# A change to a kernel

A Trainium2 kernel in raw Bass. Each change is traced through the code before it is run; then its result is given, and at the end why.

## The inputs

From the reference program:

~~~python
D_MODEL = 1024
BATCH = 1
SEQ = 512
DEPTH = 1
MEM_LEN = 256
HG_HEADS = 4
HG_KEY_DIM = 128
HG_VAL_DIM = 128
HG_KW = HG_HEADS * HG_KEY_DIM
HG_VW = HG_HEADS * HG_VAL_DIM
HG_CHUNK = 64
ATT_Q_HEADS = 8
ATT_KV_HEADS = 2
ATT_GROUP = ATT_Q_HEADS // ATT_KV_HEADS
ATT_HEAD_DIM = 64
ATT_QW = ATT_Q_HEADS * ATT_HEAD_DIM
ATT_KVW = ATT_KV_HEADS * ATT_HEAD_DIM
WINDOW = 128
ATT_BLOCK = 128
ROPE_THETA = 500000.0
ROT_DIM = ATT_HEAD_DIM // 4
MEM_HEADS = 4
MEM_HEAD_DIM = D_MODEL // MEM_HEADS
D_FF = 2816
CONV_WIDTH = 3
NORM_EPS = 1e-6
IN_SPLITS = (HG_KW, HG_KW, HG_KW, HG_VW, HG_VW, ATT_QW, ATT_KVW, ATT_KVW, D_MODEL, D_MODEL)
IN_COLS = sum(IN_SPLITS)
SPLIT_IDX = [int(c) for c in np.cumsum(IN_SPLITS)[:-1]]
CHUNK = 64
Q_BLOCK = 128
EPS = 1e-6
MLA_HEADS = 8
MLA_NOPE = 64
MLA_ROPE = 32
MLA_V = 64
MLA_Q_RANK = 384
MLA_KV_RANK = 256
ROPE_BASE = 10000.0
MLA_WIDTH = MLA_HEADS * MLA_V
DSA_HEADS = 8
DSA_HEAD_DIM = 64
DSA_WIDTH = DSA_HEADS * DSA_HEAD_DIM
def setup_inputs(seed=0):
    out = dict(first_inputs(seed))
    for name, value in second_inputs(seed + 1).items():
        if name != "x":
            out[name + "_2"] = value
    return out
def setup_inputs(seed=0):
    import zlib
    import numpy as np
    out = dict(_drawn_inputs(seed))
    spreads = {}
    factors = {'norm_mix': 4.625,
     'lower_bounds': 3.299,
     'hg_norm': 6.87,
     'attn_sink': 8.0,
     'norm_mem': 8.0,
     'norm_mem_kv': 8.0,
     'norm_ffn': 3.68,
     'conv_b': 8.0,
     'final_norm': 2.766,
     'norm_g_2': 4.432,
     'g_q_lat_2': 8.0,
     'g_kv_lat_2': 8.0}
    for name, (base, spread) in spreads.items():
        noise = np.random.default_rng([zlib.crc32(name.encode()), seed]).standard_normal(out[name].shape)
        drawn = base * np.exp(spread * noise) if base else spread * noise
        out[name] = __import__('jax').numpy.asarray(drawn.astype(out[name].dtype))
    for name, factor in factors.items():
        out[name] = (out[name] * factor).astype(out[name].dtype)
    return out
~~~

## The kernel

This version passes the check below. Parts that the changes do not touch are left out, as marked.

~~~python
from contextlib import ExitStack
import numpy as np
import concourse.bass as bass
from concourse import mybir
F32, F32R, I32 = mybir.dt.float32, mybir.dt.float32r, mybir.dt.int32
ACT = mybir.ActivationFunctionType
ALU = mybir.AluOpType
AX = mybir.AxisListType
P = 128
S = 512
ST = S // P
D = 1024
DC = D // P
MEM = 256
EPS = 1e-6
# ... lines 16 to 18 left out
HG_HEADS = 4
# ... lines 20 to 22 left out
LQ = LEVELS * HALF
# ... lines 24 to 40 left out
BLK = 8
# ... lines 42 to 49 left out
RAW_AT, TURN_AT = [0, 1, 3, 5], [2, 4, 6, 7]
MIX = [1, 1, 1, 0] * (DC // 2)
# ... lines 52 to 59 stand in the diff
    ("q_idx", [1] * 2), ("w_idx", [1]), ("k_idx", [1]), ("w_turn", [0]), ("q_lat", [1] * 3), ("c_kv", [1] * 2),
    ("k_rope", [1]), ("z_a", [1] * 4), ("uq", [1, 0] * 3), ("ukv_k", [1, 0] * 2), ("ukv_v", [1, 0, 0, 0] * 2),
# ... lines 62 to 64 left out
FIRST, ENDS = {}, []
_slots = 0
for _name, _need in STREAM:
    FIRST[_name] = len(ENDS)
# ... lines 69 to 72 left out
def running(table):
    at, n = {}, 0
    for name, count in table:
        at[name] = n
        n += count
    return at, n
SPLIT, _ = running([("mix", DC), ("rec", 4), ("att", 4), ("merged", DC), ("memory", DC), ("mem", DC),
                    ("mem_out", DC), ("ffn", DC), ("hidden", FC), ("mix2", DC), ("q_lat", 3),
                    ("c_kv", 2), ("y_a", 4), ("y_b", 4), ("merged2", DC)])
NORMS = ["mix", "memory", "mem", "ffn", "final", "mix2", "q_lat", "c_kv", "out"]
CHUNKS = {n: {"q_lat": 3, "c_kv": 2}.get(n, DC) for n in NORMS}
SQUARE, _ = running([(n, CHUNKS[n]) for n in NORMS])
ADDED, _ = running([(n, CHUNKS[n] - 1) for n in NORMS])
# ... lines 86 to 91 stand in the diff
def causal(i):
    return 0, i + 1
# ... lines 94 to 123 left out
AT_R, COLS_R = running(CONST_R)
AT_A, COLS_A = running(CONST_A)
AT_D, COLS_D = running(CONST_D)
def build(nc, stream, xT, memT, pos, vecs, ident_d, const_r, const_a, const_d, sink_d, relb_d, gvec, x1_d, outT):
    with ExitStack() as ctx:
        def sem(name):
            return ctx.enter_context(nc.semaphore(name))
        top = [1152]
        def place(name, shape, dt=F32, at=None):
            size = 4 * int(np.prod(shape[1:]))
            off = -(-top[0] // 32) * 32 if at is None else at
            assert off + size <= 229344, (name, off + size)
            if at is None:
                top[0] = off + size
            return nc.alloc_sbuf_tensor_at(name, shape, dt, offset=off)
        hT0 = top[0]
        hT = place("hT", [P, DC, S])
        nH = place("nH", [P, DC, S], F32R)
        nL = place("nL", [P, DC, S], F32R)
        ring = place("ring", [P, RAW, BLK * P])
        wH = place("wH", [P, SPL, BLK * P], F32R)
        wL = place("wL", [P, SPL, BLK * P], F32R)
# ... lines 146 to 152 stand in the diff
        nt = place("nt", [P, 2, S])
        sgb = place("sgb", [P, 2, S])
# ... lines 155 to 157 left out
        sinks = place("sinks", [P, 8])
        tick = place("tick", [P, 2])
# ... lines 160 to 172 stand in the diff
        gla0 = top[0]
        lf = place("lf", [P, 2, S])
        lftH = place("lftH", [P, 2, ST, P], F32R)
        lftL = place("lftL", [P, 2, ST, P], F32R)
        landing = place("landing", [P, COLS_R], at=top[0])
        E = place("E", [P, 2, 4, S])
        X = place("X", [P, 2, 2, LEVELS * P])
# ... lines 180 to 182 left out
        top[0] = gla0
        recH = place("recH", [P, 4, S], F32R)
        recL = place("recL", [P, 4, S], F32R)
        attH = place("attH", [P, 4, S], F32R)
        attL = place("attL", [P, 4, S], F32R)
# ... lines 188 to 196 stand in the diff
        mgL = place("mgL", [P, DC, S], F32R, at=wx0)
        top[0] = OVER
        memx = place("memx", [P, DC, MEM])
# ... lines 200 to 211 left out
        top[0] = OVER
        aH = place("aH", [P, FC, S], F32R)
        aL = place("aL", [P, FC, S], F32R)
# ... lines 215 to 220 stand in the diff
        wtok = place("wtok", [P, ST, IDX_HEADS])
        gv = place("gv", [8, TOEP])
# ... lines 223 to 231 left out
        top[0] = late0
        qlat = place("qlat", [P, 3, S])
# ... lines 234 to 240 left out
        top[0] = d0
# ... lines 242 to 246 left out
        za = place("za", [P, 4, S])
# ... lines 248 to 251 left out
        top[0] = b0
# ... lines 253 to 256 left out
        top[0] = d0
# ... lines 258 to 260 left out
        mtD = place("mtD", [P, DC, S])
        sgD = place("sgD", [P, 2, S])
# ... lines 263 to 267 left out
        def bank(b):
            return pair[b // 2][:, S * (b % 2):S * (b % 2) + S]
        def vcol(name, c):
            i = VEC[name] + c
            return vec[:, i:i + 1]
# ... lines 273 to 278 left out
        landed = [sem(f"landed{i}") for i in range(RAW)]
        high_done = sem("high_done")
        split_done = sem("split_done")
# ... lines 282 to 292 stand in the diff
            sem(n) for n in ("sq_made", "sq_added", "sum_done", "std_made", "r_made"))
        v_turned = sem("v_turned")
        nt_made, nh_made, nl_made = sem("nt_made"), sem("nh_made"), sem("nl_made")
        sg_made = sem("sg_made")
        x1_made, y_made = sem("x1_made"), sem("y_made")
        rot_done, rot_used, rotated = sem("rot_done"), sem("rot_used"), sem("rotated")
        f_made, lf_made, lf_turned, lh_made, lft_made, zero_one = (
            sem(n) for n in ("f_made", "lf_made", "lf_turned", "lh_made", "lft_made", "zero_one"))
# ... lines 301 to 306 left out
        a_sc, a_max, a_neg, a_exp, a_prob, a_turn, a_pt, a_pv = (
            sem("a_" + n) for n in ("sc", "max", "neg", "exp", "prob", "turn", "pt", "pv"))
        t_sc, t_relu, t_acc = sem("t_sc"), sem("t_relu"), sem("t_acc")
        gv_done, gv_out = sem("gv_done"), sem("gv_out")
        def out_of_bank(eng, g):
            eng.wait_ge(freed[g % 2], g // 2 + 1)
        block = ctx.enter_context(nc.Block())
# ... lines 314 to 320 stand in the diff
            with sp.Fori(0, SLOTS // RAW - 1) as n:
                for r in range(RAW):
                    sp.wait_ge(split_done, RAW * n + r + 1)
                    sp.dma_start(ring[:, r, :], slots[n + 1, r]).then_inc(landed[r], 16)
        @block.gpsimd
        def _(pool):
            pool.memset(ones[:, :], 1.0).then_inc(ones_set, 1)
# ... lines 328 to 344 left out
        def _(pe):
            mm = nc.tensor.matmul
            n_slot, n_phase = [0], [0]
            def barrier():
                n_phase[0] += 1
                pe.drain().then_inc(phase, 1)
                pe.wait_ge(phase, 3 * n_phase[0])
            def norm_sum(name, width=S):
                pe.wait_ge(sq_added, ADDED[name] + CHUNKS[name] - 1)
                if NORMS.index(name):
                    pe.wait_ge(std_made, NORMS.index(name))
                mm(bank(7)[:, :width], ones[:, :], sums[:, :width], start=True, stop=True).then_inc(sum_done, 1)
# ... lines 357 to 373 left out
            def project(stage, c0, n, xs, width=S, inputs=None):
                for c in range(c0, c0 + n):
                    out = open_bank(FIRST[stage] + c)[:, :width]
                    for k, x in enumerate(xs):
# ... lines 378 to 381 left out
                        last = three(out, weight(r, k % BLK), x, k == 0, k == len(xs) - 1)
                        if k % BLK == BLK - 1 or k == len(xs) - 1:
                            last.then_inc(multiplied, 1)
            def turn_chunk(stage, raw, at, k, tiles=ST):
                out_of_bank(pe, FIRST[stage] + raw)
                out = open_bank(FIRST[stage] + at)
                for t in range(tiles):
                    cs = slice(P * t, P * t + P)
                    last = nc.tensor.transpose(out[:, cs], vraw[:, k % 2, cs], ident[:, :])
                last.then_inc(v_turned, 1)
# ... lines 392 to 397 left out
            def halves(stage, first, n_slots, k_n, xs, then=None):
                for s in range(n_slots):
                    g = FIRST[stage] + first(s)
                    r = open_slot()
                    for half in range(2):
# ... lines 403 to 408 stand in the diff
            def rotate(name, n, src, raw, perm):
                m = ROTATE[name] + n
                out_of_bank(pe, raw)
                if m >= 2:
                    pe.wait_ge(rot_used, m - 1)
                mm(bank(2 + m % 2), perm, src, start=True, stop=True).then_inc(rot_done, 1)
            def head_step(h, j):
                if j < 4:
                    project(f"head{h}", j, 1, n_parts, inputs="mix" if h + j == 0 else None)
                else:
                    turn_chunk(f"head{h}", 3, 4, TURNED[f"head{h}"])
            def recurrence(beside):
# ... lines 421 to 466 left out
                def cross_scores(h):
# ... lines 468 to 473 left out
                    for j in range(ST):
# ... lines 475 to 478 left out
                        last = mm(out[:, far], E[:, b, 3, cs], E[:, b, 2, far], start=True, stop=True)
                    last.then_inc(cross_done, 1)
                def output(h):
                    pe.wait_ge(cross_out, h + 1)
                    pe.wait_ge(s_made, ST * (h + 1))
                    pe.wait_ge(exp_done, UNITS * (h + 1) + (2 if h + 1 < HG_HEADS else 0))
                    for j in range(ST):
# ... lines 486 to 493 stand in the diff
                    cross_scores(h)
# ... lines 495 to 563 left out
            def mix_step(stage, k, branch):
# ... lines 565 to 567 left out
                half = k % 4 - 2
# ... lines 569 to 572 left out
                for i in range(4):
                    last = three(out, weight(r, 4 * half + i), branch[i], i == 0, i == 3)
# ... lines 575 to 578 left out
            n_parts = parts(nH, nL, DC)
            pe.wait_ge(ones_set, 2)
            norm_sum("mix")
            pe.wait_ge(ld_a, 48)
            for j in range(5):
# ... lines 584 to 598 stand in the diff
            rotate("first", 4, ka[:, :], FIRST["k_a"], c_a("perm", 0, P))
# ... lines 600 to 603 left out
            def window_value(h, t, bk):
                rows = slice(64 * (h // 4), 64 * (h // 4) + 64)
                return va[:, t, rows], rows
            rec, att = parts(recH, recL, 4), parts(attH, attL, 4)
            def rec_beside(x):
# ... lines 609 to 619 stand in the diff
                stage, k0 = f"mem{h}", TURNED[f"mem{h}"]
# ... lines 621 to 644 left out
            attention("memory", mem_terms, mem_value, mx, mPT, mem_beside)
            project("mem_o", 0, DC, parts(moH, moL, DC), inputs="mem_out")
            norm_sum("ffn")
# ... lines 648 to 655 stand in the diff
            turn_chunk("w_idx", 0, FIRST["w_turn"] - FIRST["w_idx"], TURNED["w_idx"])
            pe.wait_ge(ld_d, 32)
            rows = slice(0, REL_BUCKETS)
            mm(bank(4)[0:8, :], relb[:, :], c_d("onehot", 0, S)[rows, :], start=True, stop=True)
# ... lines 660 to 671 stand in the diff
                    pe.wait_ge(t_relu, n - 1)
                mm(bank(2 + n % 2)[:, :P * (i + 1)], qi[:, h // 4, P * i:P * i + P], kiz[:, h % 4, :P * (i + 1)],
# ... lines 674 to 691 left out
            def dsa_products(x):
# ... lines 693 to 695 left out
                elif stage is not None:
                    project(stage, j, 1, n_parts)
# ... lines 698 to 710 stand in the diff
        @block.scalar
        def _(act):
            A = nc.scalar.activation
            n_phase = [0]
            def barrier():
                n_phase[0] += 1
                act.drain().then_inc(phase, 1)
# ... lines 718 to 724 stand in the diff
                A(dst, b if cols is None else cols(b), ACT.Copy, scale=scale).then_inc(free, 1)
            def squares(name, x, ready, width=S):
                for c in range(CHUNKS[name]):
                    a = ADDED[name] + c - 1
                    ready(c)
                    if c and a >= 2:
                        act.wait_ge(sq_added, a - 1)
                    A(sq[:, a % 2, :width] if c else sums[:, :width], x[:, c, :], ACT.Square).then_inc(sq_made, 1)
            def deviation(name, width=S):
                i = NORMS.index(name)
                act.wait_ge(sum_done, i + 1)
                if i:
                    act.wait_ge(r_made, i)
                A(std[:, :width], bank(7)[:, :width], ACT.Sqrt, scale=1.0 / (P * CHUNKS[name]), bias=EPS).then_inc(std_made, 1)
            def norm(name, x, ready):
                squares(name, x, ready)
                deviation(name)
            def raw_out(stage, at, k, width=S):
                copy_out(stage, at, vraw[:, k % 2, :width], lambda b: b[:, :width])
            def turned_out(stage, at, k, dst, width=S, scale=1.0, few=P):
                act.wait_ge(v_turned, k + 1)
                copy_out(stage, at, dst, lambda b: b[:, :width].rearrange("p (t k) -> p t k", k=P)[:, :, :few], scale)
# ... lines 747 to 756 left out
            def highs(name, dst, chunks, width=S):
                for c in range(chunks):
                    high(name, c, dst[:, c, :], width)
            def sigmoids(stage, chunks):
                for c in chunks:
                    b, _ = product(stage, c)
                    y = SILU[stage] + c
                    if c >= 2:
                        out_of_bank(act, FIRST[stage] + c - 2)
                    A(sgb[:, y % 2, :], b, ACT.Sigmoid).then_inc(sg_made, 1)
# ... lines 767 to 780 left out
            def recurrence(beside):
# ... lines 782 to 788 left out
                def decays(n, width):
# ... lines 790 to 794 left out
                    for b in range(2):
                        last = A(E[:, n % 2, 2 * b:2 * b + 2, :width], two[1 + b][:, :, :width], ACT.Exp)
                    last.then_inc(exp_done, 1)
                def cross_copies(h):
# ... lines 799 to 801 left out
                    for j in range(ST):
                        for a, b in ((0, P * j), (P * j + P, S)):
                            if b > a:
                                last = A(Sg[:, j, a:b], bank(2 + j)[:, a:b], ACT.Copy)
# ... lines 806 to 813 stand in the diff
                    cross_copies(h)
                    decays(n + 2, LQ)
                    beside(h, 1)
# ... lines 817 to 867 left out
            def mix_out(stage, k, sg, before=None):
                if k % 4 < 2:
                    c, ring = 2 * (k // 4) + k % 4, sg.shape[1]
                    y = 4 * (c // 2) + 2 + c % 2
                    if c >= ring:
                        out_of_bank(act, FIRST[stage] + y - 2 * ring)
                    elif before is not None:
                        out_of_bank(act, FIRST[before] + y + 2 * (DC - ring))
                    bk, free = product(stage, k)
                    A(sg[:, c % ring, :], bk, ACT.Sigmoid).then_inc(free, 1)
# ... lines 878 to 884 left out
                    high(name, c, dst[:, c, :])
# ... lines 886 to 919 stand in the diff
            barrier()
            act.dma_start(memx[:, :, :], memT).then_inc(ld_mem, 16)
            squares("memory", memx, lambda c: act.wait_ge(ld_mem, 16), MEM)
# ... lines 923 to 954 left out
            for j in range(FC):
# ... lines 956 to 959 left out
                if j >= 2:
                    out_of_bank(act, FIRST["up"] + 2 * (j - 2) + 1)
                A(sgb[:, j % 2, :], cv[:, j % 2, :], ACT.Sigmoid).then_inc(fsg_made, 1)
# ... lines 963 to 974 stand in the diff
            copy_out("k_idx", 0, ki[:, :])
            turned_out("w_turn", 0, TURNED["w_idx"], wtok[:, :, :], scale=IDXW_SCALE, few=IDX_HEADS)
            act.wait_ge(gv_done, 1)
            A(gv[:, :S], bank(4)[0:8, :], ACT.Copy).then_inc(gv_out, 1)
            A(gv[:, S:], bank(5)[0:8, :TOEP - S], ACT.Copy).then_inc(gv_out, 1)
            act.wait_ge(gv_out, 2)
# ... lines 981 to 996 stand in the diff
                if n >= 2:
                    act.wait_ge(t_acc, n - 1)
                A(rl[:, n % 2, :w], bank(2 + n % 2)[:, :w], ACT.Relu, scale=IDX_SCALE).then_inc(t_relu, 1)
# ... lines 1000 to 1020 left out
            barrier()
            act.wait_ge(st_gvec, 16)
            def load_bias(h, done):
# ... lines 1024 to 1035 stand in the diff
            merge("b_mix", sgD, mg2H, "merged2", "a_mix")
            norm("out", hT, residual("out2"))
            for c in range(DC):
                act.wait_ge(y_made, c + 1)
                act.dma_start(outT[:, c, :], hT[:, c, :]).then_inc(st_out, 16)
            act.wait_ge(st_out, 16 * DC)
        @block.vector
        def _(dve):
            V = nc.vector
            n_phase, n_own = [0], [0]
            def barrier():
                n_phase[0] += 1
                dve.drain().then_inc(phase, 1)
                dve.wait_ge(phase, 3 * n_phase[0])
            def own(ins):
                n_own[0] += 1
                ins.then_inc(dve_own, 1)
                dve.wait_ge(dve_own, n_own[0])
            def product(stage, c):
                g = FIRST[stage] + c
                dve.wait_ge(multiplied, ENDS[g])
                return bank(g % 2), freed[g % 2]
            def open_split(name, c, width=S):
                k = SPLIT[name] + c
                if k >= 2:
                    dve.wait_ge(nl_made, k - 1)
                return nt[:, k % 2, :width]
            def low(name, c, hi, lo, width=S):
                k = SPLIT[name] + c
                dve.wait_ge(nh_made, k + 1)
                V.tensor_tensor(lo[:, c, :], nt[:, k % 2, :width], hi[:, c, :].bitcast(F32),
                                ALU.subtract).then_inc(nl_made, 1)
            def accumulate(name, c, width=S):
                a = ADDED[name] + c - 1
                dve.wait_ge(sq_made, SQUARE[name] + c + 1)
                if a:
                    dve.wait_ge(sq_added, a)
                V.tensor_tensor(sums[:, :width], sums[:, :width], sq[:, a % 2, :width], ALU.add).then_inc(sq_added, 1)
# ... lines 1074 to 1076 left out
            def inverse(name, width=S):
                i = NORMS.index(name)
                dve.wait_ge(std_made, i + 1)
                V.reciprocal(rstd[:, :width], std[:, :width]).then_inc(r_made, 1)
                dve.wait_ge(r_made, i + 1)
            def normed(out, x, gain, c, width=S):
                return V.scalar_tensor_tensor(out=out, in0=x[:, c, :], scalar=vcol(gain, c), in1=rstd[:, :width],
                                              op0=ALU.mult, op1=ALU.mult)
            def norm(name, x, gain, hi, lo, width=S):
                chunks = CHUNKS[name]
                for c in range(chunks):
                    normed(open_split(name, c, width), x, gain, c, width).then_inc(nt_made, 1)
                    if c:
                        low(name, c - 1, hi, lo, width)
                low(name, chunks - 1, hi, lo, width)
            def silu(stage, chunks, dst, scale=None):
                for c in chunks:
                    dve.wait_ge(sg_made, SILU[stage] + c + 1)
                    b, free = product(stage, c)
                    sg = sgb[:, (SILU[stage] + c) % 2, :]
                    if scale is None:
                        V.tensor_tensor(dst[:, c, :], b, sg, ALU.mult).then_inc(free, 1)
                    else:
                        V.scalar_tensor_tensor(out=dst[:, c, :], in0=b, scalar=scale, in1=sg,
                                               op0=ALU.mult, op1=ALU.mult).then_inc(free, 1)
# ... lines 1102 to 1109 left out
            def residual(stage, name):
                for c in range(DC):
                    b, free = product(stage, c)
                    V.tensor_tensor(hT[:, c, :], b, hT[:, c, :], ALU.add).then_inc(free, 1)
                    if c >= 2:
                        accumulate(name, c - 1)
                accumulate(name, DC - 1)
# ... lines 1117 to 1133 left out
            def recurrence():
# ... lines 1135 to 1191 left out
                def queries(h):
                    dve.wait_ge(sg_made, SILU["q_r"] + h + 1)
                    b, free = product(f"head{h}", 2)
                    V.scalar_tensor_tensor(out=qT[:, h, :], in0=b, scalar=HG_SCALE, in1=sgb[:, h % 2, :],
                                           op0=ALU.mult, op1=ALU.mult).then_inc(free, 1)
# ... lines 1197 to 1200 left out
                    tile(h, 0)
                forget(0)
# ... lines 1203 to 1208 stand in the diff
                    select(h, 0)
                    tile(h, 2)
                    if more:
                        forget(h + 1)
                    select(h, 1)
                    tile(h, 3)
# ... lines 1215 to 1221 stand in the diff
                for h in range(HG_HEADS):
                    dve.wait_ge(o_std, h + 1)
                    own(V.reciprocal(E[:, 0, h, :], E[:, 0, h, :]))
                    V.scalar_tensor_tensor(out=qT[:, h, :], in0=qT[:, h, :], scalar=vcol("hg_norm", h), in1=E[:, 0, h, :],
                                           op0=ALU.mult, op1=ALU.mult).then_inc(o_norm, 1)
            def rotary_angles():
                dve.wait_ge(ld_pos, 16)
# ... lines 1229 to 1300 left out
            def mix_pair(stage, p, sg, use):
                for c in (2 * p, 2 * p + 1):
                    out_of_bank(dve, FIRST[stage] + 4 * p + c % 2)
                    src, free = product(stage, 4 * p + 2 + c % 2)
                    use(c, src, sg[:, c % sg.shape[1], :], free)
            def first_branch(stage, p, sg, mt):
                mix_pair(stage, p, sg, lambda c, src, g, free:
                         V.tensor_tensor(mt[:, c, :], src, g, ALU.mult).then_inc(free, 1))
# ... lines 1309 to 1320 left out
            accumulate_all("mix")
            inverse("mix")
# ... lines 1323 to 1329 stand in the diff
                y, g = SILU["g_r"] + c, FIRST["g_r"] + c
                dve.wait_ge(sg_made, y + 1)
                b, free = product("g_r", c)
                out = open_split("rec", c)
                V.tensor_tensor(X[:, c % 2, 0, :S], b, sgb[:, y % 2, :], ALU.mult).then_inc(free, 1)
# ... lines 1335 to 1349 left out
            attention("window", wx, ATT_SCALE, band_mask, attH, attL, sink=True,
                      beside=lambda x: first_branch("rec_mix", x // 8, sgA, mtA) if x % 8 == 6 else None)
# ... lines 1352 to 1368 left out
            for j in range(FC):
# ... lines 1370 to 1374 left out
                V.scalar_tensor_tensor(out=y, in0=x[:, 2:S + 2], scalar=w[2], in1=y,
                                       op0=ALU.mult, op1=ALU.add).then_inc(conv_made, 1)
                dve.wait_ge(fsg_made, j + 1)
                out = open_split("hidden", j)
                b, free = product("up", 2 * j + 1)
                V.tensor_tensor(fu[:, j % 2, :], b, sgb[:, j % 2, :], ALU.mult).then_inc(free, 1)
                out_of_bank(dve, FIRST["up"] + 2 * j + 1)
                V.tensor_tensor(out, fu[:, j % 2, :], y, ALU.mult).then_inc(nt_made, 1)
# ... lines 1383 to 1397 stand in the diff
                V.tensor_scalar(kiz[:, g, :], ki[:, :], c_d("group", g, g + 1), None, ALU.mult).then_inc(kiz_made, 1)
            accumulate_all("q_lat")
# ... lines 1400 to 1411 stand in the diff
                acc = selm[:, at[i]:at[i] + w]
                dve.wait_ge(t_relu, n + 1)
                if h:
                    dve.wait_ge(t_acc, n)
                V.scalar_tensor_tensor(out=acc, in0=rl[:, n % 2, :w], scalar=wtok[:, i, h:h + 1],
                                       in1=acc if h else c_d("causal", S - w, S),
                                       op0=ALU.mult, op1=ALU.add).then_inc(t_acc, 1)
# ... lines 1419 to 1447 left out
            dve.wait_ge(ld_toep, 16 * 4)
            def top_mask(i):
                if i == 0:
                    return causal_mask(0)
                return selm[:, at[i]:at[i] + P * (i + 1)]
            def head_bias(h, i):
                if h >= 4 and i == 0:
# ... lines 1455 to 1461 stand in the diff
            residual("out2", "out")
            inverse("out")
            for c in range(DC):
                normed(hT[:, c, :], hT, "final_g_2", c).then_inc(y_made, 1)
# ... lines 1466 to 1541 left out
    q_r, fz_f, fz_b, i_r, g_r, q_a, k_a, v_a, gate_r, gate_a = np.split(w, cuts, 1)
    q_a = q_a.reshape(D, 2, 4, 64).transpose(0, 2, 1, 3).reshape(D, 512)
# ... lines 1544 to 1548 left out
    q_lat, c_kv, k_rope, z_a, q_b, k_b, v_b, z_b, q_idx, k_idx, w_idx, gate_a2, gate_b2 = np.split(w2, cuts, 1)
    uq = a["w_uq_2"][0].reshape(384, 8, 96)
    uq = np.concatenate([uq[:, :, :64].reshape(384, 512), uq[:, :, 64:].reshape(384, 256)], 1)
    ukv = a["w_ukv_2"][0].reshape(256, 8, 128)
    ukv_k, ukv_v = ukv[:, :, :64].reshape(256, 512), ukv[:, :, 64:].reshape(256, 512)
# ... lines 1554 to 1562 left out
        "q_lat": blocks(q_lat), "c_kv": blocks(c_kv), "k_rope": blocks(np.tile(k_rope, (1, 4))),
# ... lines 1564 to 1590 left out
    named.update(conv_w=conv, lower=lower, inv_freq=inv)
# ... lines 1592 to 1595 left out
def kernel(**inputs):
# ... lines 1597 to 1599 left out
    const_r, const_a = constants_a()
# ... lines 1601 to 1608 left out
    ins = [nc.dram_tensor(k, v.shape, mybir.dt.from_np(v.dtype), kind="ExternalInput").ap() for k, v in arrays.items()]
# ... lines 1610 to 1616 left out
~~~

## The check

Each version is built for the chip and then run in the instruction-level simulator with its race detector on. The run must end, and the outputs must be finite and agree with the reference within bounds. A version can fail by a data race, a semaphore race, a deadlock, NaN or inf, wrong values, a read of memory that it has not written, or a refusal by the build. The simulator fills memory that was never written with NaN and refuses most reads of bytes that still belong to an earlier tile. The race detector takes semaphore waits and drains, with what follows from them, as order. Queue order serves between TensorE's matmuls and transposes, except in the row-tile case below; on another engine it does not order a compute instruction's write after an earlier compute instruction's read, whatever the distance. It also counts as data races, when nothing orders them, two engines on one PSUM bank and 32-partition quadrant, reads included; two matmuls from different row tiles of one tiling mode into one bank and quadrant; and two Pool instructions in which different Q7 cores both read or both write the same 16 partitions, the cores being counted from each operand's start partition. A wait on an engine's compute instruction covers its earlier compute instructions. Most reads of SBUF or PSUM bytes last written under another tensor's name are refused, padding included.

## Change 1, to the kernel above

~~~diff
--- before.py
+++ after.py
@@ -52,8 +52,8 @@
 MEM_HEAD = [1, 1, 1, 1, 0, 1, 0, 1]
 HEAD = [1, 1, 1, 1, 0]
 STREAM = [
-    ("head0", HEAD), ("head1", HEAD), ("head2", HEAD), ("head3", HEAD), ("q_a", [1] * 4), ("g_r", [1] * 4),
-    ("k_a", [1]), ("v_a", [1, 0]),
+    ("head0", HEAD), ("head1", HEAD), ("head2", HEAD), ("head3", HEAD), ("q_a", [1] * 4),
+    ("k_a", [1]), ("v_a", [1, 0]), ("g_r", [1] * 4),
     ("rec_mix", MIX), ("att_mix", MIX), ("mix_out", [1] * DC),
     ("mem0", MEM_HEAD), ("mem1", MEM_HEAD), ("mem2", MEM_HEAD), ("mem3", MEM_HEAD), ("mem_o", [1] * DC),
     ("up", [1] * (2 * FC)), ("down", [3] * DC),
@@ -86,6 +86,7 @@
 TURNED, _ = running([(f"head{h}", 1) for h in range(HG_HEADS)] + [("v_a", 1)] + [(f"mem{h}", 2) for h in range(MEM_HEADS)]
                     + [("w_idx", 1), ("ukv_v", 4), ("v_b", 4)])
 SILU, _ = running([("q_r", 4), ("g_r", 4), ("z_a", 4), ("z_b", 4)])
+HALF_DONE, _ = running([("uq", 3), ("ukv_k", 2), ("ukv_v", 2)])
 ROTATE, _ = running([("first", 5), ("second", 3)])
 def band(i):
     return max(0, i - 1), min(ST, i + 2)
@@ -146,7 +147,9 @@
         ident = place("ident", [P, P])
         ones = place("ones", [P, P])
         vec = place("vec", [P, VEC_COLS])
+        sq0 = -(-top[0] // 32) * 32
         sq = place("sq", [P, 2, S])
+        sums0 = -(-top[0] // 32) * 32
         sums = place("sums", [P, S])
         std = place("std", [P, S])
         rstd = place("rstd", [P, S])
@@ -160,13 +163,12 @@
         OVER = top[0]
         cA = place("cA", [P, COLS_A])
         cR = place("cR", [P, COLS_R], F32R)
-        q0 = top[0]
         qT = place("qT", [P, HG_HEADS, S])
         kk = place("kk", [P, 2, HG_HEADS, S])
         vr = place("vr", [P, ST, S])
         qa0 = top[0]
         qa = place("qa", [P, 4, S])
-        ka = place("ka", [P, S], at=-(-q0 // 32) * 32)
+        ka = place("ka", [P, S], at=sums0)
         va = place("va", [P, ST, P])
         cosA = place("cosA", [P, S])
         sinA = place("sinA", [P, S])
@@ -188,9 +190,9 @@
         wx0 = top[0]
         wx = place("wx", [P, 4, S])
         wPT = place("wPT", [P, 2, ST, S])
-        posi = place("posi", [P, S], I32, at=wx0)
-        ang = place("ang", [P, S], at=wx0 + 4 * S)
-        turn = place("turn", [P, S], at=wx0 + 8 * S)
+        posi = place("posi", [P, S], I32, at=sq0)
+        ang = place("ang", [P, S], at=sq0 + 4 * S)
+        turn = place("turn", [P, S], at=sums0 + 4 * S)
         mtA = place("mtA", [P, DC, S], at=qa0 - 4 * 12 * S)
         sgA = place("sgA", [P, 4, S], at=qa0 - 4 * 4 * S)
         mgH = place("mgH", [P, DC, S], F32R, at=qa0)
@@ -215,6 +217,7 @@
         gpad = place("gpad", [P, 2, S + 2])
         cv = place("cv", [P, 2, S])
         fu = place("fu", [P, 2, S])
+        sums2 = place("sums2", [P, S], at=229344 - 4 * S)
         top[0] = OVER
         cD = place("cD", [P, COLS_D])
         selm = place("selm", [P, 9 * P])
@@ -282,11 +285,14 @@
         multiplied = sem("multiplied")
         freed = [sem("freed0"), sem("freed1")]
         phase = sem("phase")
-        ld_x, ld_vec, ld_a, ld_pos, ld_mem, ld_d, ld_toep, st_gvec, st_out = (
-            sem(n) for n in ("ld_x", "ld_vec", "ld_a", "ld_pos", "ld_mem", "ld_d", "ld_toep", "st_gvec", "st_out"))
+        ld_vec, ld_a, ld_pos, ld_mem, ld_d, ld_toep, st_gvec, st_out = (
+            sem(n) for n in ("ld_vec", "ld_a", "ld_pos", "ld_mem", "ld_d", "ld_toep", "st_gvec", "st_out"))
         ones_set, borders, angle_s, angle_c, tables, lb_diff, lb_exp = (
             sem(n) for n in ("ones_set", "borders", "angle_s", "angle_c", "tables", "lb_diff", "lb_exp"))
         ld_late = [sem(f"ld_late{h}") for h in range(4)]
+        ld_x = [sem(f"ld_input{i}") for i in range(DC // 2)]
+        half_done = sem("half_done")
+        hg_made, var_made = sem("hg_made"), sem("var_made")
         ld_r, st_x1, ld_x1 = sem("ld_r"), sem("st_x1"), sem("ld_x1")
         dve_own = sem("dve_own")
         sq_made, sq_added, sum_done, std_made, r_made = (
@@ -314,7 +320,8 @@
         @block.sync
         def _(sp):
             for c in range(0, DC, 2):
-                sp.dma_start(hT[:, c:c + 2, :], xT[:, c:c + 2, :]).then_inc(ld_x, 16)
+                sp.dma_start(hT[:, c:c + 2, :], xT[:, c:c + 2, :]).then_inc(ld_x[c // 2], 16)
+            sp.wait_ge(ld_x[-1], 16)
             slots = stream.rearrange("(n r) p m -> n r p m", r=RAW)
             for r in range(RAW):
                 sp.dma_start(ring[:, r, :], slots[0, r]).then_inc(landed[r], 16)
@@ -403,6 +410,8 @@
                         out = open_bank(g + half)
                         for k in range(k_n):
                             last = three(out, weight(r, k_n * half + k), xs[k], k == 0, k == k_n - 1)
+                        if half == 0:
+                            last.then_inc(half_done, 1)
                     last.then_inc(multiplied, 1)
                     if then is not None:
                         then(s)
@@ -486,8 +495,12 @@
                         last = mm(bank(2), vr[:, j, P * h:P * h + P], Sg[:, j, :], start=j == 0, stop=j == ST - 1)
                     last.then_inc(o_done, 1)
                 turn_logs(0)
+                head_step(1, 0)
                 cross_decays(0)
+                head_step(1, 1)
                 tile_decays(0, 0)
+                for j in range(2, 5):
+                    head_step(1, j)
                 for h in range(HG_HEADS):
                     more = h + 1 < HG_HEADS
                     beside(h, 0)
@@ -584,15 +597,18 @@
                 head_step(0, j)
             pe.wait_ge(zero_one, 1)
             def head_beside(h, j):
-                if h + 1 < HG_HEADS:
-                    head_step(h + 1, j)
-                elif j < 4:
+                if h + 2 < HG_HEADS:
+                    head_step(h + 2, j)
+                elif h + 2 == HG_HEADS and j < 4:
                     project("q_a", j, 1, n_parts)
+                elif h + 1 == HG_HEADS and j == 0:
+                    project("k_a", 0, 1, n_parts)
+                elif h + 1 == HG_HEADS and j == 1:
+                    project("v_a", 0, 1, n_parts)
+                elif h + 1 == HG_HEADS and j == 2:
+                    turn_chunk("v_a", 0, 1, TURNED["v_a"])
             recurrence(head_beside)
             project("g_r", 0, 4, n_parts)
-            project("k_a", 0, 1, n_parts)
-            project("v_a", 0, 1, n_parts)
-            turn_chunk("v_a", 0, 1, TURNED["v_a"])
             barrier()
             for c in range(4):
                 rotate("first", c, qa[:, c, :], FIRST["q_a"] + c, c_a("perm", 0, P))
@@ -609,11 +625,12 @@
                 if x % 2 == 0:
                     mix_step("rec_mix", x // 2, rec)
             attention("window", window_terms, window_value, wx, wPT, rec_beside)
-            barrier()
-            for k in range(16):
+            mix_step("att_mix", 0, att)
+            mix_step("att_mix", 1, att)
+            barrier()
+            norm_sum("memory", MEM)
+            for k in range(2, 16):
                 mix_step("att_mix", k, att)
-                if k == 0:
-                    norm_sum("memory", MEM)
             project("mix_out", 0, DC, parts(mgH, mgL, DC), inputs="merged")
             mn_parts = parts(mnH, mnL, DC)
             def mem_step(h, j):
@@ -648,8 +665,9 @@
             barrier()
             project("up", 0, 2 * FC, n_parts, inputs="ffn")
             project("down", 0, DC, parts(aH, aL, FC), inputs="hidden")
+            pe.wait_ge(sq_added, ADDED["mix2"] + CHUNKS["mix2"] - 1)
             norm_sum("final")
-            norm_sum("mix2")
+            mm(bank(6), ones[:, :], sums2[:, :], start=True, stop=True).then_inc(sum_done, 1)
             project("q_idx", 0, 2, n_parts, inputs="mix2")
             project("w_idx", 0, 1, n_parts)
             project("k_idx", 0, 1, n_parts)
@@ -660,12 +678,13 @@
             mm(bank(5)[0:8, :TOEP - S], relb[:, :], c_d("onehot", S, TOEP)[rows, :], start=True, stop=True).then_inc(gv_done, 1)
             project("q_lat", 0, 3, n_parts)
             project("c_kv", 0, 2, n_parts)
+            project("k_rope", 0, 1, n_parts)
             norm_sum("q_lat")
-            project("k_rope", 0, 1, n_parts)
+            project("z_a", 0, 1, n_parts)
             norm_sum("c_kv")
             pe.wait_ge(kiz_made, 4)
             for n in range(3 * IDX_HEADS):
-                if n % 6 == 0:
+                if n and n % 6 == 0:
                     project("z_a", n // 6, 1, n_parts)
                 i, h = n // IDX_HEADS + 1, n % IDX_HEADS
                 if n >= 2:
@@ -698,13 +717,17 @@
             attention("mla", mla_terms, lambda h, t, bk: (vA[:, t, 64 * h:64 * h + 64], head_rows(h)), dx, dPT,
                       dsa_products)
             ya, yb = parts(yaH, yaL, 4), parts(ybH, ybL, 4)
+            mix_step("a_mix", 0, ya)
+            mix_step("a_mix", 1, ya)
             barrier()
             def dsa_terms(h, i, keys):
                 return [(qb[head_rows(h), h // 2, P * i:P * i + P], kb[head_rows(h), h // 2, keys])]
             attention("dsa", dsa_terms, lambda h, t, bk: (vB[:, t, 64 * h:64 * h + 64], head_rows(h)), dx, dPT,
-                      lambda x: mix_step("a_mix", x // 2, ya) if x % 2 == 0 else None)
-            barrier()
-            for k in range(16):
+                      lambda x: mix_step("a_mix", x // 2 + 2, ya) if x % 2 == 0 and x < 28 else None)
+            mix_step("b_mix", 0, yb)
+            mix_step("b_mix", 1, yb)
+            barrier()
+            for k in range(2, 16):
                 mix_step("b_mix", k, yb)
             project("out2", 0, DC, parts(mg2H, mg2L, DC), inputs="merged2")
             norm_sum("out")
@@ -718,7 +741,11 @@
                 act.wait_ge(phase, 3 * n_phase[0])
             def product(stage, c):
                 g = FIRST[stage] + c
-                act.wait_ge(multiplied, ENDS[g])
+                per = {"uq": 2, "ukv_k": 2, "ukv_v": 4}.get(stage)
+                if per is not None and c % per == 0:
+                    act.wait_ge(half_done, HALF_DONE[stage] + c // per + 1)
+                else:
+                    act.wait_ge(multiplied, ENDS[g])
                 return bank(g % 2), freed[g % 2]
             def copy_out(stage, c, dst, cols=None, scale=1.0):
                 b, free = product(stage, c)
@@ -806,8 +833,12 @@
                     last.then_inc(cross_out, 1)
                 logs(0)
                 logs_high(0)
+                head_out(1, 0)
                 decays(0, S)
+                head_out(1, 1)
                 decays(1, LQ)
+                for j in range(2, 5):
+                    head_out(1, j)
                 for h in range(HG_HEADS):
                     n, more = UNITS * h, h + 1 < HG_HEADS
                     beside(h, 0)
@@ -886,34 +917,38 @@
             def residual(stage):
                 return lambda c: out_of_bank(act, FIRST[stage] + c)
             act.dma_start(vec[:, :], vecs).then_inc(ld_vec, 16)
-            act.dma_start(posi[:, :], pos.partition_broadcast(P)).then_inc(ld_pos, 16)
-            act.dma_start(ident[:, :], ident_d).then_inc(ld_a, 16)
-            act.dma_start(landing[:, :], const_r).then_inc(ld_r, 16)
-            act.dma_start(sinks[:, :], sink_d.partition_broadcast(P)).then_inc(ld_a, 16)
-            act.dma_start(cA[:, :], const_a).then_inc(ld_a, 16)
             act.wait_ge(lb_diff, 1)
             A(lbs[:, 16:32], lbs[:, 16:32], ACT.Exp).then_inc(lb_exp, 1)
-            norm("mix", hT, lambda c: act.wait_ge(ld_x, 16 * DC // 2) if c == 0 else None)
+            squares("mix", hT, lambda c: act.wait_ge(ld_x[c // 2], 16))
+            act.dma_start(landing[:, :], const_r).then_inc(ld_r, 16)
+            act.dma_start(ident[:, :], ident_d).then_inc(ld_a, 16)
+            act.dma_start(cA[:, :], const_a).then_inc(ld_a, 16)
+            act.dma_start(sinks[:, :], sink_d.partition_broadcast(P)).then_inc(ld_a, 16)
+            deviation("mix")
+            act.dma_start(posi[:, :], pos.partition_broadcast(P)).then_inc(ld_pos, 16)
             highs("mix", nH, DC)
             for j in range(5):
                 head_out(0, j)
+            def head_beside(h, j):
+                if h + 2 < HG_HEADS:
+                    head_out(h + 2, j)
+                elif h + 2 == HG_HEADS and j < 4:
+                    copy_out("q_a", j, qa[:, j, :])
+                elif h + 1 == HG_HEADS and j == 0:
+                    copy_out("k_a", 0, ka[:, :])
+                elif h + 1 == HG_HEADS and j == 1:
+                    raw_out("v_a", 0, TURNED["v_a"])
+                elif h + 1 == HG_HEADS and j == 2:
+                    turned_out("v_a", 1, TURNED["v_a"], va[:, :, :])
+            recurrence(head_beside)
             act.wait_ge(angle_s, 1)
             A(sinA[:, :], sinA[:, :], ACT.Sin).then_inc(tables, 1)
             act.wait_ge(angle_c, 1)
             A(cosA[:, :], cosA[:, :], ACT.Sin, bias=float(np.pi / 2)).then_inc(tables, 1)
-            def head_beside(h, j):
-                if h + 1 < HG_HEADS:
-                    head_out(h + 1, j)
-                elif j < 4:
-                    copy_out("q_a", j, qa[:, j, :])
-            recurrence(head_beside)
             for c in (2, 3):
                 out_of_bank(act, FIRST[f"head{c}"] + 2)
             sigmoids("g_r", range(4))
             highs("rec", recH, 4)
-            copy_out("k_a", 0, ka[:, :])
-            raw_out("v_a", 0, TURNED["v_a"])
-            turned_out("v_a", 1, TURNED["v_a"], va[:, :, :])
             barrier()
             attention("window", wx, wPT, attH, sink=True,
                       beside=lambda x: mix_out("rec_mix", x // 2, sgA) if x % 2 == 0 else None)
@@ -963,12 +998,25 @@
                 if j >= 1:
                     high("hidden", j - 1, aH[:, j - 1, :])
             high("hidden", FC - 1, aH[:, FC - 1, :])
-            norm("final", hT, residual("down"))
+            for c in range(DC):
+                for n, total in ((0, sums), (1, sums2)):
+                    a = ADDED["final"] + 2 * (c - 1) + n
+                    if n == 0:
+                        out_of_bank(act, FIRST["down"] + c)
+                    else:
+                        act.wait_ge(hg_made, c + 1)
+                    if c:
+                        act.wait_ge(sq_added, a - 1)
+                    A(sq[:, a % 2, :] if c else total[:, :], hT[:, c, :], ACT.Square).then_inc(sq_made, 1)
+            deviation("final")
+            act.wait_ge(sum_done, NORMS.index("mix2") + 1)
+            act.wait_ge(var_made, 1)
+            A(std[:, :], std[:, :], ACT.Sqrt, scale=1.0 / D, bias=EPS).then_inc(std_made, 1)
             act.dma_start(cD[:, :], const_d).then_inc(ld_d, 16)
             act.dma_start(relb[:, :], relb_d).then_inc(ld_d, 16)
-            norm("mix2", hT, lambda c: act.wait_ge(x1_made, c + 1))
+            highs("mix2", nH, DC)
+            act.wait_ge(x1_made, DC)
             act.dma_start(x1_d, hT[:, :, :]).then_inc(st_x1, 16)
-            highs("mix2", nH, DC)
             for c in range(2):
                 copy_out("q_idx", c, qi[:, c, :])
             raw_out("w_idx", 0, TURNED["w_idx"])
@@ -981,16 +1029,18 @@
             act.dma_start(gvec, gv[:, None, :].broadcast_to([8, P, TOEP])).then_inc(st_gvec, 16)
             for c in range(3):
                 copy_out("q_lat", c, qlat[:, c, :])
+            squares("q_lat", qlat, lambda c: out_of_bank(act, FIRST["q_lat"] + c))
             for c in range(2):
                 copy_out("c_kv", c, ckv[:, c, :])
-            norm("q_lat", qlat, lambda c: out_of_bank(act, FIRST["q_lat"] + c))
             copy_out("k_rope", 0, kp[:, :])
+            deviation("q_lat")
             squares("c_kv", ckv, lambda c: out_of_bank(act, FIRST["c_kv"] + c))
             highs("q_lat", qlH, 3)
+            sigmoids("z_a", [0])
             deviation("c_kv")
             highs("c_kv", ckH, 2)
             for n in range(3 * IDX_HEADS):
-                if n % 6 == 0:
+                if n and n % 6 == 0:
                     sigmoids("z_a", [n // 6])
                 w = P * (n // IDX_HEADS + 2)
                 act.wait_ge(t_sc, n + 1)
@@ -1024,12 +1074,14 @@
                 act.dma_start(toep[:, h % 4, :], bass.AP(gvec.tensor, h * P * TOEP + P - 1, [[TOEP - 1, P], [1, S]])).then_inc(done, 16)
             for h in range(4):
                 load_bias(h, ld_toep)
+            mix_out("a_mix", 0, sgD)
+            mix_out("a_mix", 1, sgD)
             def dsa_beside(x):
                 h = x // ST
                 if x % ST == ST - 1 and h < 4:
                     load_bias(h + 4, ld_late[h])
-                if x % 2 == 0:
-                    mix_out("a_mix", x // 2, sgD)
+                if x % 2 == 0 and x < 28:
+                    mix_out("a_mix", x // 2 + 2, sgD)
             attention("dsa", dx, dPT, ybH, beside=dsa_beside)
             barrier()
             act.dma_start(hT[:, :, :], x1_d).then_inc(ld_x1, 16)
@@ -1203,6 +1255,7 @@
                 queries(0)
                 logs_low(0)
                 start(0)
+                queries(1)
                 for h in range(HG_HEADS):
                     more = h + 1 < HG_HEADS
                     tile(h, 1)
@@ -1215,7 +1268,10 @@
                     select(h, 2)
                     if more:
                         logs_low(h + 1)
-                        queries(h + 1)
+                    if h + 2 < HG_HEADS:
+                        queries(h + 2)
+                    if h + 1 == HG_HEADS:
+                        rotary_angles()
                     select(h, 3)
                     if more:
                         start(h + 1)
@@ -1323,7 +1379,6 @@
             norm("mix", hT, "norm_mix", nH, nL)
             dve.wait_ge(ld_r, 16)
             V.tensor_copy(cR[:, :], landing[:, :]).then_inc(zero_one, 1)
-            rotary_angles()
             dve.wait_ge(ld_a, 48)
             recurrence()
             for c in range(4):
@@ -1383,15 +1438,37 @@
                 if j:
                     low("hidden", j - 1, aH, aL)
             low("hidden", FC - 1, aH, aL)
-            residual("down", "final")
+            def add_squares(c):
+                for n, total in ((0, sums), (1, sums2)):
+                    a = ADDED["final"] + 2 * (c - 1) + n
+                    dve.wait_ge(sq_made, SQUARE["final"] + 2 * c + n + 1)
+                    dve.wait_ge(sq_added, a)
+                    V.tensor_tensor(total[:, :], total[:, :], sq[:, a % 2, :], ALU.add).then_inc(sq_added, 1)
+            for c in range(DC):
+                if c >= 2:
+                    add_squares(c - 1)
+                b, free = product("down", c)
+                V.tensor_tensor(hT[:, c, :], b, hT[:, c, :], ALU.add).then_inc(free, 1)
+                out_of_bank(dve, FIRST["down"] + c)
+                dve.wait_ge(sq_made, SQUARE["final"] + 2 * c + 1)
+                V.tensor_scalar(hT[:, c, :], hT[:, c, :], vcol("final_norm", c), None, ALU.mult).then_inc(hg_made, 1)
+            add_squares(DC - 1)
             inverse("final")
+            dve.wait_ge(sum_done, NORMS.index("mix2") + 1)
+            own(V.tensor_tensor(std[:, :], bank(6), rstd[:, :], ALU.mult))
+            V.tensor_tensor(std[:, :], std[:, :], rstd[:, :], ALU.mult).then_inc(var_made, 1)
+            dve.wait_ge(std_made, NORMS.index("mix2") + 1)
+            V.reciprocal(sums[:, :], std[:, :]).then_inc(r_made, 1)
+            dve.wait_ge(r_made, NORMS.index("mix2") + 1)
+            own(V.tensor_tensor(sums[:, :], sums[:, :], rstd[:, :], ALU.mult))
             for c in range(DC):
-                normed(hT[:, c, :], hT, "final_norm", c).then_inc(x1_made, 1)
-                if c >= 2:
-                    accumulate("mix2", c - 1)
-            accumulate("mix2", DC - 1)
-            inverse("mix2")
-            norm("mix2", hT, "norm_g_2", nH, nL)
+                V.scalar_tensor_tensor(out=open_split("mix2", c), in0=hT[:, c, :], scalar=vcol("norm_g_2", c),
+                                       in1=sums[:, :], op0=ALU.mult, op1=ALU.mult).then_inc(nt_made, 1)
+                if c:
+                    low("mix2", c - 1, nH, nL)
+            low("mix2", DC - 1, nH, nL)
+            for c in range(DC):
+                V.tensor_tensor(hT[:, c, :], hT[:, c, :], rstd[:, :], ALU.mult).then_inc(x1_made, 1)
             dve.wait_ge(ld_d, 32)
             out_of_bank(dve, FIRST["k_idx"])
             for g in range(4):
@@ -1400,12 +1477,13 @@
             inverse("q_lat")
             norm("q_lat", qlat, "g_q_lat_2", qlH, qlL)
             accumulate_all("c_kv")
+            silu("z_a", [0], za)
             inverse("c_kv")
             norm("c_kv", ckv, "g_kv_lat_2", ckH, ckL)
             out_of_bank(dve, FIRST["w_turn"])
             at = {1: 0, 2: 2 * P, 3: 5 * P}
             for n in range(3 * IDX_HEADS):
-                if n % 6 == 0:
+                if n and n % 6 == 0:
                     silu("z_a", [n // 6], za)
                 i, h = n // IDX_HEADS + 1, n % IDX_HEADS
                 w = P * (i + 1)
@@ -1455,7 +1533,7 @@
                     dve.wait_ge(ld_late[h - 4], 16)
                 return toep[:, h % 4, S - P * (i + 1):]
             attention("dsa", dx, ATT_SCALE, top_mask, ybH, ybL, gate=zb, bias=head_bias,
-                      beside=lambda x: first_branch("a_mix", x // 8, sgD, mtD) if x % 8 == 6 else None)
+                      beside=lambda x: first_branch("a_mix", x // 8, sgD, mtD) if x % 8 == 2 else None)
             barrier()
             merge("b_mix", sgD, mtD, addD, "merged2", mg2H, mg2L)
             dve.wait_ge(ld_x1, 16)
~~~

### Trace

**Step 1. The hunks, in order.**
- STREAM: `g_r` moves behind `v_a`.
- `HALF_DONE`: a new count table for `uq`, `ukv_k`, `ukv_v`.
- Places: `ka` goes to `sums0`, `posi` to `sq0`, `ang` to `sq0 + 4 * S`, `turn` to `sums0 + 4 * S`; new `sums2` at 229344 − 2048.
- Semaphores: `ld_x` becomes four; `half_done`, `hg_made`, `var_made` are new.
- Sync: one semaphore per input pair, then a wait before the ring.
- TensorE: `half_done` in `halves`; head 1 runs before the loop, later heads two ahead; `k_a`, `v_a` run inside; gate steps 0 and 1 of `att_mix`, `a_mix`, `b_mix` go before barriers; a second sum goes to bank 6; `k_rope` and `z_a` 0 go earlier.
- ScalarE: matching order; two squares per `down` chunk; DMAs moved.
- VectorE: `queries` one head earlier, `rotary_angles` inside the recurrence, fused final/mix2 norm, `silu("z_a", [0])` earlier, `a_mix` branch at `x % 8 == 2`.

**Step 2. Input and first norm.**
`squares` calls `ready(c)` with `ld_x[c // 2]` ≥ 16, so chunks 0 and 1 wait on semaphore 0 and chunks 6 and 7 on semaphore 3. VectorE reads `hT` only after `std_made` 1, which follows all those waits. `ident`, `cA` and `sinks` still give `ld_a` 48, which TensorE and VectorE await. `landing` keeps its `ld_r` wait.

**Step 3. Do the overlays in `sq`, `sums`, `std` meet a live reader?**
`sq` is 4096 bytes and `sums` 2048, so `posi` is `sq[:, 0]`, `ang` is `sq[:, 1]`, `ka` is `sums` and `turn` is `std`.
The `posi` DMA is issued after `deviation("mix")`, whose `sum_done` wait follows TensorE's wait for all seven `sq_added`; every `sq` read is then complete. `ka` is written later still, and TensorE's read of `sums` is covered by `sum_done`. `turn` follows `inverse("mix")`, which waits on its own `r_made`, so `std` has been read.
At the far end, `squares("memory", ...)` on ScalarE stands after the barrier closing the window attention, so `ka` is no longer read. Memory then writes `:MEM` of `sums`, `sq` and `std` and reads only that width. The body of `rotary_angles` and the inside of the recurrence are partly left out; no printed recurrence line uses `sq` or `std`. These overlays are ordered.

**Step 4. Product order in the recurrence.**
Heads are g 0–19, `q_a` 20–23, `k_a` 24, `v_a` 25–26, `g_r` 27–30, `rec_mix` from 31 as before. TensorE issues head 1 first, head 2 at h=0, head 3 at h=1, `q_a` at h=2, then `k_a`, `v_a` and the turn at h=3, then `g_r`. ScalarE has the same order, and the `g_r` silu still follows the recurrence on VectorE.

**Step 5. Can head 1 before the loop deadlock?**
Its turn is g 9, in the bank of g 7, which VectorE frees in `queries(1)`, after `start(0)`. `start(0)` ends in `tile(0, 0)`. ScalarE emits `decays(0, S)` and `decays(1, LQ)` before its `head_out(1, 2)`, and TensorE emits `cross_decays(0)` and `tile_decays(0, 0)` before `head_step(1, 2)`; the decay inputs precede the blocked turn. `queries(1)` needs only g 7 and its sigmoid, both ahead of the turn.
In the middle trip h=1, head 3's turn needs `queries(3)`, after `logs_low(2)`; head 2 was projected a trip earlier, so that input is older than before. At h=3 no `queries` remains, and `k_a`, `v_a` are freed by ScalarE alone. `kk` and `qT` have a slot per head; the lines of `head_out` are left out. No cycle shows.

**Step 6. `half_done`.**
Slots give 3, 2 and 2 increments, and the bases are 0, 3, 5. `uq` chunk 0 waits for 1 and chunk 4 for 3; `ukv_v` chunk 4 waits for 5 + 1 + 1 = 7. The increment sits on the last matmul of half 0, completing that output. Odd chunks still wait on `multiplied`. The calls of `halves` are left out, but stream order agrees with the table.

**Step 7. Gate steps before barriers.**
For `k % 4 < 2` the mix is a gate; `half = k % 4 - 2` indexes weights only for values, so steps 0 and 1 do not touch `att`, `ya` or `yb`. `att_mix` 0 needs `rec_mix` 14 freed: TensorE issues 14 and 15 at x=28, 30 and VectorE frees them at x=30, before its own barrier. Bank 7 is used by `norm_sum("memory", MEM)` only after the barrier. No circular wait.

**Step 8. Phase shift in dsa.**
`a_mix` k = x//2 + 2: k=2, 3 at x=0, 2, and VectorE takes pair 0 at x=2. Middle: gates 4, 5 at x=4, 6, values at 8, 10, branch at 10. Last: 14, 15 at x=24, 26, branch at 26. At k=4 ScalarE waits for value 2, freed at x=2. All is four x earlier than before, with gates 0 and 1 supplied ahead. `b_mix` 0 and 1 then need banks freed at x=26. `sgD` and `mtD` are written only after a barrier.

**Step 9. The fused norm: squares.**
`ADDED["final"]` is 28 and `SQUARE["final"]` 32. At c=0 ScalarE writes `sums` (count 33) after `out_of_bank`, and `sums2` (34) after `hg_made` 1. VectorE's in-place gain waits `sq_made` 33, so the first square has read `hT`.
c=1: a=28 waits 27, a=29 waits 28, and 28 are present from ffn. VectorE at c=2 runs `add_squares(1)`, needing 35 and 36; 36 needs `hg_made` 2, given at c=1. Then c=2, a=30 waits 29. Last: `add_squares(7)` reaches 42, exactly TensorE's wait `35 + 7`. Each addition waits `sq_added` a, covering its own previous sum.
`sums2` may lie over the tail of the ffn buffers; `fu` was consumed before `hidden` finished.

**Step 10. The fused norm: scales.**
Bank 7 gives `sum_done` 5, bank 6 gives 6. `inverse("final")` waits `r_made` 5, so overwriting `std` with `bank(6)` × `rstd` is ordered; only one input is in PSUM, as the Trainium skill's PSUM page requires. `own` orders the second product, `var_made` releases ScalarE's Sqrt, and `std_made` 6 returns. `sums` is overwritten after `sum_done` 6, when TensorE's read is complete.
The algebra holds: `hT` holds h·g, its squared sum times rstd² is x1's, and `sums` becomes r1·r2.

**Step 11. Is the last `hT` multiply a write after unordered reads?**
VectorE queue order alone would not serve. `low("mix2", c, ...)` waits `nh_made`, which ScalarE raises after awaiting `nt_made`, the completion of the read of chunk c; the final `low` covers chunk 7. The squares are covered by `sq_made`. The later `rstd` rewrite follows `x1_made` DC, through ScalarE's wait and then `std_made` 7. `squares("q_lat")` rewrites `sums` after `highs("mix2", ...)`, so its readers are done.

**Step 12. q_lat, c_kv, z_a.**
TensorE: `k_rope`, sum, `z_a` 0, sum. ScalarE reaches `squares("c_kv")` after `deviation("q_lat")`, so `sums` has been read. VectorE's `silu("z_a", [0])` follows `accumulate_all("c_kv")`; TensorE's second sum does not wait for the silu. The loops skip n=0, leaving 6, 12, 18. `za` now gets chunk 0 before `norm("c_kv", ...)` reads `ckv`; whether `za` shares bytes with `ckv` depends on `d0`, whose line is left out.

**Step 13. Weighing.**
No printed line gives a fault. The riskiest new access is the in-place `hT` rescaling, closed by `dve.wait_ge(nh_made, k + 1)` in `low`; next is the `ka` overlay, closed by the barrier before memory's squares. The residual doubt is hidden placement of `za` and hidden lines of the recurrence. The forecast is a pass.

Verdict before the run: it passes the check (chance of passing: 82 in 100).

### Result

The version passed the check.

## Why change 1 passed

A near version failed with a data race:

~~~text
RaceCondition: Single-core race (core 0)
READ(sums_59) without proper synchronization with prior op WRITE(sums_59) which is DVE instruction #1197, but this READ is only synchronized with DVE instructions through #1191.
Prior Instruction I-11660 : DVE TensorTensor wait:S[sq_added]>=38 out=[dt.float32@sums_59_set:[[512, 128], [1, 512]]] in=[dt.float32@sums_59_set:[[512, 128], [1, 512]], dt.float32@sq_58_set:[[1024, 128], [1, 512]]] op=AluOpType.add  update:S[sq_added]++1
[cut]
~~~

From that version to this one:

~~~diff
--- before.py
+++ after.py
@@ -666,6 +666,6 @@
             project("up", 0, 2 * FC, n_parts, inputs="ffn")
             project("down", 0, DC, parts(aH, aL, FC), inputs="hidden")
+            pe.wait_ge(sq_added, ADDED["mix2"] + CHUNKS["mix2"] - 1)
             norm_sum("final")
-            pe.wait_ge(sq_added, ADDED["mix2"] + CHUNKS["mix2"] - 1)
             mm(bank(6), ones[:, :], sums2[:, :], start=True, stop=True).then_inc(sum_done, 1)
             project("q_idx", 0, 2, n_parts, inputs="mix2")
~~~

The easiest place to break is TensorE's read of `sums` for the final norm. The change interleaves two running sums on one counter: `ADDED["final"]` is 28, and the fourteen additions alternate between `sums` and `sums2`. The last one into `sums` has a = 40 and raises `sq_added` to 41; the last one into `sums2` raises it to 42.

The wait inside `norm_sum("final")` is still `ADDED[name] + CHUNKS[name] - 1` = 35. The addition that reaches 35 is `sums` at a = 34, chunk 4, so chunks 5 to 7 (a = 36, 38, 40) stay unordered.

The line that keeps it right is `pe.wait_ge(sq_added, ADDED["mix2"] + CHUNKS["mix2"] - 1)`, that is 35 + 7 = 42, placed before `norm_sum("final")`. The near version had it after, so only the `sums2` matmul had it.

The message names the pair: a read of `sums_59` against a VectorE add with `wait:S[sq_added]>=38`. Here 38 = 28 + 2·5, chunk 6's addition into `sums`. The message as shown prints only the prior instruction, but the one moved line changes only what TensorE awaits before `norm_sum`'s matmul, so that matmul is the reader.

The rule, from the check's text and the message, is that a semaphore wait orders only what it covers.

The trace in hindsight. The forecast was right. Step 9 decided it: it found the last addition at 42, "exactly TensorE's wait `35 + 7`". It did not say that `norm_sum`'s own wait is only 35, so that the line's place matters for `sums`; Step 13 ranked other accesses as riskiest.



Step 11 rested on `high`, whose body is left out; Step 3 on the unseen recurrence and `rotary_angles`; Step 6 on the unseen calls of `halves`; Step 12 on the unseen line for `d0`; Step 9's remark on `fu` and `sums2` on left-out placements. The pass settles these doubts for the simulator's check, the overlap of `za` and `ckv` among them. It settles nothing about the chip.

To carry over. When a change interleaves two accumulations on one semaphore, recompute every wait on that counter from the last increment of each sum, helper-internal waits included, and check that the larger wait stands before the first read.
